# Transformer block with convolution branch, then two attention and retention layers

A Trainium2 kernel in raw Bass, and a series of changes to it. Each change is traced through the code, then its result is given.

Activations stay in SBUF while weights pass through as numbered units: `act` and `dve` split each one into `w_hi` and `w_lo`, and `pe` multiplies the two parts into the PSUM banks `main` and `aux`. In each of the last two layers a loop of 32 units carries 64 slots, two per unit, in which attention and then retention steps are interleaved on `pe`, `act` and `dve`. Retention slot `r` is slot `s - 43`: scores, decay, mixing, and a normalisation of each head that sums squares into `aux[3]`, takes a reciprocal and a root in `r_tok`, spreads the factor through `diagonal`, and scales `rq`. Counting semaphores such as `ret_summed`, `ret_inverted` and `v_ready` order the engines, and the V tiles that `turn_v` transposes share `aux[3]` with the normalisation.

## The inputs

The reference program's inputs, by name, type and shape:

~~~text
x: float32 [1, 512, 1024]
mix_norm: float32 [1, 1024]
w_in: float32 [1, 1024, 4352]
b_in: float32 [1, 4352]
sinks: float32 [1, 8]
conv_w: float32 [1, 3, 512]
w_attn_branch: float32 [1, 512, 1024]
w_conv_branch: float32 [1, 512, 1024]
w_out: float32 [1, 1024, 1024]
ffn_norm: float32 [1, 1024]
w_up: float32 [1, 1024, 5632]
ffn_conv_w: float32 [1, 3, 5632]
w_down: float32 [1, 2816, 1024]
final_norm: float32 [1024]
positions_2: int32 [512]
norm_gain_2: float32 [2, 1024]
w_in_2: float32 [2, 1024, 4096]
w_out_2: float32 [2, 1024, 1024]
rel_bias_2: float32 [2, 8, 513]
final_gain_2: float32 [1024]
~~~

## The kernel

This version passes the check below. Parts that the changes do not touch are left out, as marked.

~~~python
from contextlib import ExitStack
import numpy as np
import concourse.bass as bass
from concourse import mybir
F32 = mybir.dt.float32
F32R = mybir.dt.float32r
I32 = mybir.dt.int32
ALU = mybir.AluOpType
ACT = mybir.ActivationFunctionType
P = 128
SEQ = 512
NB = SEQ // P
D = 1024
KT = D // P
D_FF = 2816
FT = D_FF // P
BAND = 639
MASKED = -1e30
NO_MAX = -3e38
EPS1, EPS2 = 1e-5, 1e-6
RET_HEADS, RET_DIM = 4, 128
IN1, BRANCH, OUT1, UP, DOWN = 0, 34, 42, 50, 94
IN2, OUT2, LAYER_UNITS = 116, 148, 40
UNITS = IN2 + 2 * LAYER_UNITS
LAYERS = 2
IN1_TILES = [0, 1, 2, 3, 4, 5, 6, 7, 10, 11, 14, 15, 8, 9, 12, 13, 16, 17] + list(range(18, 34))
IN2_PANELS = [256 * i for i in list(range(6)) + list(range(8, 14)) + [6, 7, 14, 15]]
DOWN_ORDER = [0, 2, 1, 3, 4, 6, 5, 7]
C_BIN, C_MIX, C_FFN, C_FIN, C_GAIN, C_FGAIN, C_CONV = 0, 34, 42, 50, 58, 74, 82
N_COLS = 94
def emptied(u):
    return u + 1 if u < DOWN else u - IN2 + DOWN + 8 + 1
# ... lines 33 to 45 left out
def two_pi_parts(scale):
    rest, parts = 2 * np.pi * scale, []
    for _ in range(5):
        unit = 2.0 ** (np.floor(np.log2(rest)) - 8)
        part = np.floor(rest / unit) * unit
        parts.append(float(part))
        rest -= part
    return parts
# ... lines 54 to 57 left out
):
    constants = nc.inline_tensor(shape_constants(), name="shape_constants")
    constants = constants if isinstance(constants, bass.AP) else constants.ap()
    band_rows = nc.dram_tensor("band_rows", (16, BAND + 1), F32, kind="Internal").ap()
    base = (nc.sbuf_base + 63) // 64 * 64
    K = 1024
    placed = [base]
    def keep(name, shape, dt):
        size = int(np.prod(shape[1:])) * 4
        t = nc.alloc_sbuf_tensor_at(name, shape, dt, offset=placed[0])
        placed[0] += (size + 31) // 32 * 32
        return t
# ... lines 70 to 95 left out
    def at(name, shape, dt, kb):
        size = int(np.prod(shape[1:])) * 4
        end = region + int(kb * K) + size
        assert end <= 229344, (name, end - 229344)
        return nc.alloc_sbuf_tensor_at(name, shape, dt, offset=region + int(kb * K))
# ... lines 101 to 154 left out
    main = [nc.alloc_psum_tensor(f"main{i}", [P, SEQ], F32) for i in range(4)]
    aux = [nc.alloc_psum_tensor(f"aux{i}", [P, SEQ], F32) for i in range(4)]
    def sem(name):
        return nc.alloc_semaphore(name)
# ... lines 159 to 225 left out
    ret_root_ready = sem("ret_root_ready")
    ret_diagonal = sem("ret_diagonal")
    ret_spread = sem("ret_spread")
    ret_normed = sem("ret_normed")
# ... lines 230 to 243 left out
        def __init__(self, engine, semaphore):
            self.engine, self.semaphore, self.n = engine, semaphore, 0
        def then(self, instruction):
            self.n += 1
            instruction.then_inc(self.semaphore, 1)
        def settle(self):
            self.engine.wait_ge(self.semaphore, self.n)
    def tile_rows(w, k0, kn, c0, cn):
        return w[k0 * P:(k0 + kn) * P, c0:c0 + cn].rearrange("(k p) c -> p k c", p=P)
    def first_slot(u):
        return 2 * (u - 18)
    def att_step(i):
        return i // NB, i % NB
# ... lines 257 to 260 left out
        def panel(n, first, second):
            if n >= 2:
                sp.wait_ge(lo_ready, 2 * n - 2)
            sp.dma_start(raw[:, n % 2, 0:4, :], first).then_inc(raw_loaded[n % 2], 16)
            sp.dma_start(raw[:, n % 2, 4:8, :], second).then_inc(raw_loaded[n % 2], 16)
        def projection(n, w, c0):
            panel(n, tile_rows(w, 0, 4, c0, 256), tile_rows(w, 4, 4, c0, 256))
# ... lines 268 to 303 left out
    def _(pe):
        def products(u, bank, rows, right_hi, right_lo, first, last, waits=None):
            for j, r in enumerate(rows):
                if waits:
                    waits(j)
                hi, lo = w_hi[:, u % 4, r, :], w_lo[:, u % 4, r, :]
                pe.matmul(bank, hi, right_hi[j], start=first and j == 0, stop=False)
                pe.matmul(bank, hi, right_lo[j], start=False, stop=False)
                done = pe.matmul(bank, lo, right_hi[j], start=False, stop=last and j == len(rows) - 1)
            return done
        def operands_wait(u):
            pe.wait_ge(lo_ready, u + 1)
            if u >= 4:
                pe.wait_ge(bank_empty, emptied(u - 4))
        def project(u, phase, order=tuple(range(KT)), middle=None, hi=x_hi, lo=x_lo, ready=x_ready,
# ... lines 319 to 321 left out
            def tile_wait(j):
                if wait:
                    pe.wait_ge(ready, KT * phase + j + 1)
            for part in range(2):
                some = order[4 * part:4 * part + 4]
                done = products(u, bank, some, [hi[:, k, :] for k in some], [lo[:, k, :] for k in some],
                                part == 0, part == 1, lambda j, part=part: tile_wait(4 * part + j))
                if part == 0 and middle:
                    middle()
            done.then_inc(unit_done, 1)
        def sum_tokens(column, squared):
            for b in range(NB):
                done = pe.matmul(aux[3][:, column + b:column + b + 1], squared[:, b * P:(b + 1) * P],
                                 mean[:, 0:1], start=True, stop=True)
            return done
        def sum_norm(count, norms=1):
            pe.wait_ge(sq_added, count)
            for which in range(norms):
                done = sum_tokens(NB * which, sum_sq[:, which, :])
            done.then_inc(norm_summed, 1)
        def spread_factor(index):
            pe.wait_ge(diagonal_ready, index + 1)
            if index == 3:
                pe.wait_ge(factor_ready, 3)
            pe.matmul(aux[3][:], ones[:], diagonal[:].rearrange("p b s -> p (b s)"),
                      start=True, stop=True).then_inc(factor_spread, 1)
        def turn_v(source, index, bank):
            for b in range(NB):
                done = pe.transpose(bank[:, b * P:(b + 1) * P], source[:, b * P:(b + 1) * P], ident[:])
            done.then_inc(v_turned, 1)
        def mix(i, step, blocks, value, turned):
            pe.wait_ge(turned_ready, 2 * i + 2)
            if i >= 1:
                pe.wait_ge(mixed_read, i)
            for half in range(2):
                for j, kb in enumerate(blocks):
                    done = pe.matmul(aux[3][:, half * P:(half + 1) * P], value(kb),
                                     turned[:, half, j * P:(j + 1) * P],
                                     start=j == 0, stop=j == len(blocks) - 1)
            done.then_inc(mixed, 1)
        def turn(i, half, n, soft):
            pe.wait_ge(probs_ready, 2 * i + half + 1)
            if 2 * i + half >= 1:
                pe.wait_ge(turned_ready, 2 * i + half)
            for j in range(n):
                done = pe.transpose(aux[2][:, j * P:(j + 1) * P], soft[:, i % 2, half, j * P:(j + 1) * P],
                                    ident[:])
            done.then_inc(probs_turned, 1)
        def score(i, query, key, n):
            for half in range(2):
                if i >= 1:
                    pe.wait_ge(peaked, 2 * i - 1 + half)
                rows = slice(64 * half, 64 * half + 64)
                pe.matmul(aux[half][:, 0:n * P], query[rows], key[rows], start=True, stop=True)\
                    .then_inc(scored, 1)
        def attention_slot(s, first, blocks, query, key, value, soft, turned):
            if 2 <= s < 18:
                mix(first + s - 2, s - 2, blocks(s - 2), value(s - 2), turned)
            if 1 <= s < 17:
                turn(first + s - 1, 0, len(blocks(s - 1)), soft)
            if s < 16:
                score(first + s, query(s), key(s), len(blocks(s)))
            if 1 <= s < 17:
                turn(first + s - 1, 1, len(blocks(s - 1)), soft)
# ... lines 386 to 403 left out
        def slot1(s):
            attention_slot(s, 0, blocks1, query1, key1, value1, soft1, turned1)
# ... lines 406 to 416 left out
            if u == 1:
                spread_factor(0)
            if u == 6:
                pe.wait_ge(biased, 6)
                turn_v(v_raw, 0, aux[3])
        for u in range(BRANCH, OUT1):
            operands_wait(u)
            if u == BRANCH:
                pe.wait_ge(attn_ready, 4)
                pe.wait_ge(conv_ready, 4)
                pe.wait_ge(mixed_read, 16)
            products(u, main[u % 4][:], range(4), [attn_hi[:, k, :] for k in range(4)],
                     [attn_lo[:, k, :] for k in range(4)], True, True)
            products(u, aux[u % 4][:], range(4, 8), [conv_hi[:, k, :] for k in range(4)],
                     [conv_lo[:, k, :] for k in range(4)], True, True).then_inc(unit_done, 1)
        for u in range(OUT1, UP):
            project(u, 0, hi=merged_hi, lo=merged_lo, ready=merged_ready, wait=u == OUT1)
        for u in range(UP, DOWN):
            project(u, 1, wait=u == UP)
            if u == UP:
                sum_norm(2 * KT)
            if u == UP + 1:
                spread_factor(1)
        for u in range(DOWN, IN2):
            panel, c = divmod(u - DOWN, 2)
            pe.wait_ge(lo_ready, u + 1)
            for j in (2 * panel, 2 * panel + 1):
                half, k = j // 11, 2 * (j % 11)
                if half == 1 and k == 0 and c == 0:
                    pe.wait_ge(bank_empty, emptied(DOWN - 1))
                pe.wait_ge(g_ready, k + 2)
                for ch in range(2):
                    bank = (main if half else aux)[2 * c + ch][:]
                    done = products(u, bank, [4 * (j % 2) + ch, 4 * (j % 2) + 2 + ch],
                                    [g_hi[:, k, :], g_hi[:, k + 1, :]], [g_lo[:, k, :], g_lo[:, k + 1, :]],
                                    k == 0, k == FT - 2)
            done.then_inc(unit_done, 1)
        blocks2 = lambda s: list(range(s % NB + 1))
        query2 = lambda s: q2[:, s // NB, (s % NB) * P:(s % NB + 1) * P]
        key2 = lambda s: k2[:, s // NB, 0:(s % NB + 1) * P]
        value2 = lambda s: (lambda kb: v2[:, kb, s // NB * P:(s // NB + 1) * P])
        for layer in range(LAYERS):
            u0 = IN2 + LAYER_UNITS * layer
            def slot2(s, layer=layer):
                attention_slot(s, 16 + 16 * layer, blocks2, query2, key2, value2, soft2, turned2)
            def ret_mix(r, layer=layer):
                n = 16 * layer + r
                head, j = divmod(r, NB)
                pe.wait_ge(ret_decayed, n + 1)
                if j == 0:
                    if n:
                        pe.wait_ge(ret_read, 4 * layer + head)
                    pe.wait_ge(v_ready, 1 + 8 * layer + 4 + head + 1)
                pe.matmul(aux[2][:, j * P:SEQ], rv[:, j, head * P:(head + 1) * P],
                          decayed[:, r % 2, 0:SEQ - j * P], start=j == 0, stop=j == NB - 1,
                          skip_group_check=True).then_inc(ret_mixed, 1)
            def ret_slot(r, layer=layer):
                n = 16 * layer + r
                if 1 <= r <= 16:
                    ret_mix(r - 1)
                if r >= 6 and (r - 6) % 4 == 0:
                    head = (r - 6) // 4
                    pe.wait_ge(ret_squared, 4 * layer + head + 1)
                    if head:
                        pe.wait_ge(ret_normed, 4 * layer + head)
                    sum_tokens(0, squares[:, head % 2, :]).then_inc(ret_summed, 1)
                if r >= 8 and (r - 8) % 4 == 0:
                    pe.wait_ge(ret_diagonal, 4 * layer + (r - 8) // 4 + 1)
                    pe.matmul(aux[3][:], ones[:], diagonal[:].rearrange("p b s -> p (b s)"),
                              start=True, stop=True).then_inc(ret_spread, 1)
                if r < 16:
                    head, j = divmod(r, NB)
                    if n >= 2:
                        pe.wait_ge(ret_decayed, n - 1)
                    if j == 0:
                        pe.wait_ge(rotated, 8 * layer + 4 + head + 1)
                    pe.matmul(aux[r % 2][:, 0:SEQ - j * P], rk[:, head, j * P:(j + 1) * P],
                              rq[:, head, j * P:SEQ], start=True, stop=True).then_inc(ret_scored, 1)
            for i in range(32):
                u = u0 + i
                def slot(s, i=i, layer=layer):
                    if s % 2 == 0 and 9 <= s // 2 <= 12 or s % 2 == 0 and 21 <= s // 2 <= 24:
                        t = s // 2 - 9 if s // 2 <= 12 else s // 2 - 21 + 4
                        pe.wait_ge(bank_empty, emptied(u0 + s // 2 - 1))
                        if t == 4:
                            pe.wait_ge(mixed_read, 16 * (layer + 2))
                        if t != 0:
                            pe.wait_ge(v_ready, 1 + 8 * layer + t)
                        turn_v(v2_raw[:, (s // 2 - 1) % 2, :], t, aux[3])
                    if s == 24:
                        pe.wait_ge(masked, layer + 1)
                    if 24 <= s < 42:
                        if s == 26:
                            pe.wait_ge(v_ready, 1 + 8 * layer + 4)
                        slot2(s - 24)
                    if s >= 43:
                        if s == 49:
                            pe.wait_ge(v_ready, 1 + 8 * layer + 8)
                        ret_slot(s - 43)
                order = tuple(DOWN_ORDER) if layer == 0 else tuple(range(KT))
                project(u, 2 + layer, order=order, wait=i == 0, middle=lambda i=i: slot(2 * i))
                slot(2 * i + 1)
                if i == 0:
                    sum_norm((3 + layer) * KT, 2 - layer)
                if i == 1:
                    spread_factor(2 + 2 * layer)
                if i == 2 and layer == 0:
                    spread_factor(3)
            for i in range(8):
                project(u0 + 32 + i, layer, hi=y_hi, lo=y_lo, ready=y_ready, wait=i == 0)
                if layer == LAYERS - 1 and i >= 1:
                    turn_out = i - 1
                    pe.wait_ge(scaled_ready, turn_out + 1)
                    if turn_out >= 2:
                        pe.wait_ge(out_copied, turn_out - 1)
                    for b in range(NB):
                        done = pe.transpose(aux[turn_out % 2][:, b * P:(b + 1) * P],
                                            scaled[:, turn_out % 2, b * P:(b + 1) * P], ident[:])
                    done.then_inc(out_turned, 1)
        pe.wait_ge(scaled_ready, KT)
        pe.wait_ge(out_copied, KT - 2)
        for b in range(NB):
            done = pe.transpose(aux[1][:, b * P:(b + 1) * P], scaled[:, 1, b * P:(b + 1) * P], ident[:])
        done.then_inc(out_turned, 1)
        sum_norm(5 * KT)
    @block.scalar
    def _(act):
        steps = Steps(act, scalar_step)
        act.dma_start(x_rows[:], x[0].rearrange("(b p) d -> p b d", p=P)).then_inc(x_loaded, 16)
        rows = lambda v: v.rearrange("(t p) -> t p", p=P)
        act.dma_start(vec_rows[C_BIN:C_MIX, :], rows(b_in[0])).then_inc(vec_loaded, 16)
        act.dma_start(vec_rows[C_MIX:C_FFN, :], rows(mix_norm[0])).then_inc(vec_loaded, 16)
        act.dma_start(vec_rows[C_FFN:C_FIN, :], rows(ffn_norm[0])).then_inc(vec_loaded, 16)
        act.dma_start(vec_rows[C_FIN:C_GAIN, :], rows(final_norm)).then_inc(vec_loaded, 16)
        act.dma_start(vec_rows[C_GAIN:C_FGAIN, :],
                      norm_gain_2.rearrange("l (t p) -> (l t) p", p=P)).then_inc(vec_loaded, 16)
        act.dma_start(vec_rows[C_FGAIN:C_CONV, :], rows(final_gain_2)).then_inc(vec_loaded, 16)
        act.dma_start(vec_rows[C_CONV:N_COLS, :],
                      conv_w[0].rearrange("j (t p) -> (j t) p", p=P)).then_inc(vec_loaded, 16)
        act.dma_start(tap_rows[:], ffn_conv_w[0].rearrange("j (t c) -> (j t) c", c=P)
                      .rearrange("(a p) c -> p a c", a=2)).then_inc(vec_loaded, 16)
        act.dma_start(sink_cols[:], sinks.to_broadcast((P, 8))).then_inc(vec_loaded, 16)
        act.dma_start(bias_rows[:], rel_bias_2.rearrange("l h r -> (l h) r")).then_inc(bias_loaded, 16)
        act.dma_start(consts[:], constants[:, RET_HEADS * SEQ:RET_HEADS * SEQ + 2])\
            .then_inc(const_loaded, 16)
        def split(u):
            if u >= UNITS:
                return
            n = u // 2
            act.wait_ge(raw_loaded[n % 2], 32 * (n // 2 + 1))
            if u >= 4:
                act.wait_ge(unit_done, u - 3)
            act.activation(w_hi[:, u % 4, :, :], raw[:, n % 2, :, (u % 2) * P:(u % 2 + 1) * P],
                           ACT.Copy).then_inc(hi_ready, 1)
        def input_tile(n, k, gain, two=False):
            act.activation(x_hi[:, k, :], h[:, k, :], ACT.Copy, scale=gain).then_inc(x_hi_ready, 1)
            square(n, k, two)
        def square(n, k, two=False):
            if n >= 1:
                act.wait_ge(sq_added, n)
            if two:
                act.activation(squares[:, 1, :], h[:, k, :], ACT.Square,
                               scale=cols[:, C_FIN + k:C_FIN + k + 1])
            act.activation(squares[:, 0, :], h[:, k, :], ACT.Square).then_inc(sq_ready, 1)
        def norm_root(index, norms):
            act.wait_ge(norm_inverted, index + 1)
            act.activation(r_tok[:, 0:norms, :], r_tok[:, 0:norms, :], ACT.Sqrt).then_inc(root_ready, 1)
        def spread(index, target):
            act.wait_ge(factor_spread, index + 1)
            act.activation(target[:], aux[3][:], ACT.Copy).then_inc(factor_ready, 1)
# ... lines 587 to 597 left out
        def copy_turned(i, half, n, turned):
            act.wait_ge(probs_turned, 2 * i + half + 1)
            if i >= 1:
                act.wait_ge(mixed, i)
            act.activation(turned[:, half, 0:n * P], aux[2][:, 0:n * P], ACT.Copy)\
                .then_inc(turned_ready, 1)
        def attention_slot(s, first, blocks, soft, turned, sink):
            if 1 <= s < 17:
                copy_turned(first + s - 1, 0, blocks(s - 1), turned)
            if s < 16:
                exps(first + s, blocks(s), soft, sink(s))
            if 1 <= s < 17:
                copy_turned(first + s - 1, 1, blocks(s - 1), turned)
# ... lines 611 to 613 left out
        for k in range(KT):
            act.wait_ge(h_ready, k + 1)
            input_tile(k, k, cols[:, C_MIX + k:C_MIX + k + 1])
        norm_root(0, 1)
        spread(0, factor)
        blocks1 = lambda s: min(s % NB + 1, 2)
        def slot1(s):
            attention_slot(s, 0, blocks1, soft1, turned1, lambda s: 2 * (s // NB))
        def attn_round(t):
            act.wait_ge(mixed_read, 4 * t + 4)
            act.activation(attn_hi[:, t, :], q1[:, t, :], ACT.Copy).then_inc(attn_hi_ready, 1)
        for u in range(IN1, BRANCH):
# ... lines 626 to 657 left out
            if 18 <= u < 27:
                slot1(first_slot(u) + 1)
                if u % 2 == 1 and u >= 21:
                    attn_round((u - 21) // 2)
            if u == 27:
                attn_round(3)
        for u in range(BRANCH, OUT1):
            m = u - BRANCH
            for g in range(2):
                tile = 8 * g + m
                if g == 0 and u == BRANCH:
                    act.wait_ge(bank_empty, BRANCH)
                done = act.activation(gates[:, tile, :], gates[:, tile, :], ACT.Sigmoid,
# ... lines 671 to 676 left out
        for u in range(OUT1, UP):
            m = u - OUT1
            act.wait_ge(unit_done, u + 1)
            split(u + 4)
            act.wait_ge(bank_empty, u + 1)
            input_tile(KT + m, m, cols[:, C_FFN + m:C_FFN + m + 1])
        norm_root(1, 1)
        for u in range(UP, DOWN):
            i, part = divmod(u - UP, 4)
            act.wait_ge(unit_done, u + 1)
            split(u + 4)
            if u == UP:
                spread(1, factor)
            tile = 2 * i + part % 2 + (FT if part >= 2 else 0)
            act.wait_ge(bank_empty, u + 1)
            target = (gate_y if part < 2 else val_y)[:, part % 2, :]
            act.activation(target, up_in[:, u % 2, 2:SEQ + 2], ACT.Copy,
                           scale=taps[:, 88 + tile:89 + tile]).then_inc(conv_started, 1)
            act.wait_ge(up_made, u - UP + 1)
            if part < 2:
                act.activation(target, target, ACT.Silu).then_inc(silu_ready, 1)
            else:
                k = 2 * i + part - 2
                act.wait_ge(g_made, k + 1)
                act.activation(g_hi[:, k, :], target, ACT.Copy).then_inc(g_hi_ready, 1)
        act.wait_ge(g_ready, FT)
        act.dma_start(turns_i[:], positions_2.rearrange("(a s) -> a s", a=1).to_broadcast((P, SEQ)))\
            .then_inc(pos_loaded, 16)
        for u in range(DOWN, IN2):
            act.wait_ge(unit_done, u + 1)
            split(u + 4)
            if u == DOWN + 7:
                act.wait_ge(angle_ready, 2)
                act.activation(sin_t[:], sin_t[:], ACT.Sin).then_inc(rotary_ready, 1)
                act.activation(cos_t[:], cos_t[:], ACT.Sin).then_inc(rotary_ready, 1)
            panel, c = divmod(u - DOWN, 2)
            if panel in (5, 10):
                for ch in range(2):
                    n = (0 if panel == 5 else 4) + 2 * c + ch
                    k = DOWN_ORDER[n]
                    act.wait_ge(bank_empty, DOWN + n + 1)
                    input_tile(2 * KT + n, k, gg[:, k:k + 1], two=True)
        blocks2 = lambda s: s % NB + 1
        for layer in range(LAYERS):
            u0 = IN2 + LAYER_UNITS * layer
            def slot2(s, layer=layer):
                attention_slot(s, 16 + 16 * layer, blocks2, soft2, turned2, lambda s: None)
            def ret_norm(head, layer=layer):
                act.wait_ge(ret_read, 4 * layer + head + 1)
                act.activation(squares[:, head % 2, :], rq[:, head, :], ACT.Square)\
                    .then_inc(ret_squared, 1)
            def ret_root(head, layer=layer):
                act.wait_ge(ret_inverted, 4 * layer + head + 1)
                act.activation(r_tok[:, 0, :], r_tok[:, 0, :], ACT.Sqrt).then_inc(ret_root_ready, 1)
            def slot(s, layer=layer):
                if 24 <= s < 42:
                    slot2(s - 24)
                r = s - 43
                if 4 <= r <= 16 and r % 4 == 0:
                    ret_norm(r // 4 - 1)
                if r >= 7 and (r - 7) % 4 == 0:
                    ret_root((r - 7) // 4)
            act.wait_ge(unit_done, u0)
            if layer == 0:
                act.wait_ge(band_stored, 16)
            src = bass.AP(band_rows.tensor, 8 * layer * (BAND + 1), [[1, P], [BAND + 1, 8], [1, SEQ]])
            act.dma_start(rel[:], src).then_inc(rel_loaded, 16)
            if layer == 0:
                act.dma_start(decay[:].rearrange("p h s -> p (h s)"),
                              constants[:, 0:RET_HEADS * SEQ]).then_inc(decay_loaded, 16)
            for i in range(32):
                u = u0 + i
                slot(2 * i)
                if i != 0:
                    act.wait_ge(unit_done, u + 1)
                    split(u + 4)
                if i == 0:
                    act.wait_ge(unit_done, u + 1)
                    split(u + 4)
                    norm_root(2 + layer, 2 - layer)
                    spread(2 + 2 * layer, factor)
                    if layer == 0:
                        spread(3, swapped)
                if 9 <= i <= 12 or 21 <= i <= 24:
                    t = i - 9 if i <= 12 else i - 21
                    act.wait_ge(v_turned, 1 + 8 * layer + (t if i <= 12 else 4 + t) + 1)
                    target = (v2 if i <= 12 else rv)[:, :, t * P:(t + 1) * P]
                    act.activation(target, aux[3][:].rearrange("p (b d) -> p b d", b=NB), ACT.Copy)\
                        .then_inc(v_ready, 1)
                if 12 <= i < 20:
                    act.wait_ge(bank_empty, emptied(u))
                    if layer or i > 12:
                        act.wait_ge(rotated, 8 * layer + i - 12)
                    act.activation(swapped[0:64, :], straight[64:128, :], ACT.Copy)
                    act.activation(swapped[64:128, :], straight[0:64, :], ACT.Copy)\
                        .then_inc(swap_ready, 1)
                slot(2 * i + 1)
                if i >= 24:
                    n = 8 * layer + i - 24
                    act.wait_ge(bank_empty, emptied(u))
                    act.activation(gate2[:, u % 4, :], gate2[:, u % 4, :], ACT.Silu)\
                        .then_inc(silu_ready, 1)
                if i >= 25:
                    t = i - 25
                    act.wait_ge(y_made, 8 * layer + t + 1)
                    act.activation(y_hi[:, t, :], gate2[:, (u - 1) % 4, :], ACT.Copy)\
                        .then_inc(y_hi_ready, 1)
            act.wait_ge(y_made, 8 * layer + 8)
            act.activation(y_hi[:, 7, :], gate2[:, (u0 + 31) % 4, :], ACT.Copy).then_inc(y_hi_ready, 1)
            for i in range(8):
                u = u0 + 32 + i
                act.wait_ge(unit_done, u + 1)
                split(u + 4)
                act.wait_ge(bank_empty, emptied(u))
                n = (3 + layer) * KT + i
                if layer < LAYERS - 1:
                    input_tile(n, i, cols[:, C_GAIN + KT + i:C_GAIN + KT + i + 1])
                else:
                    square(n, i)
                    if i >= 1:
                        act.wait_ge(out_turned, i)
                        act.activation(out_rows[:, :, (i - 1) * P:i * P],
                                       aux[(i - 1) % 2][:].rearrange("p (b d) -> p b d", b=NB), ACT.Copy)\
                            .then_inc(out_copied, 1)
        act.wait_ge(out_turned, KT)
        act.activation(out_rows[:, :, (KT - 1) * P:], aux[1][:].rearrange("p (b d) -> p b d", b=NB),
                       ACT.Copy).then_inc(out_copied, 1)
        norm_root(4, 1)
    @block.vector
    def _(dve):
        steps = Steps(dve, vector_step)
        def split(u):
            if u >= UNITS:
                return
            n = u // 2
            dve.wait_ge(hi_ready, u + 1)
            if u >= 4:
                dve.wait_ge(unit_done, u - 3)
            dve.tensor_tensor(w_lo[:, u % 4, :, :], raw[:, n % 2, :, (u % 2) * P:(u % 2 + 1) * P],
                              w_hi[:, u % 4, :, :].bitcast(F32), ALU.subtract).then_inc(lo_ready, 1)
        def input_rest(n, k, gain):
            dve.wait_ge(x_hi_ready, n + 1)
            dve.scalar_tensor_tensor(x_lo[:, k, :], h[:, k, :], gain, x_hi[:, k, :].bitcast(F32),
                                     ALU.mult, ALU.subtract).then_inc(x_ready, 1)
        def invert_norm(index, eps, two=False):
            dve.wait_ge(norm_summed, index + 1)
            steps.then(dve.tensor_scalar(r_tok[:, 0, :], aux[3][:, 0:NB], eps, None, ALU.add))
            steps.settle()
            if two:
                steps.then(dve.scalar_tensor_tensor(r_tok[:, 1, :], r_tok[:, 0, :], EPS2,
                                                    aux[3][:, NB:2 * NB], ALU.mult, ALU.add))
                steps.settle()
            norms = slice(0, 2 if two else 1)
            dve.reciprocal(r_tok[:, norms, :], r_tok[:, norms, :]).then_inc(norm_inverted, 1)
        def make_diagonal(which):
            for b in range(NB):
                done = dve.tensor_scalar(diagonal[:, b, :], ident[:], r_tok[:, which, b:b + 1], None,
                                         ALU.mult)
            done.then_inc(diagonal_ready, 1)
        def apply_factor(u, target, scale=None):
            if scale is None:
                dve.tensor_tensor(target, main[u % 4][:], factor[:], ALU.mult).then_inc(bank_empty, 1)
            else:
                dve.scalar_tensor_tensor(target, main[u % 4][:], scale, factor[:], ALU.mult, ALU.mult)\
                    .then_inc(bank_empty, 1)
# ... lines 842 to 853 left out
        def read_mixed(i, t, b, target):
            dve.wait_ge(mixed, i + 1)
            for half in range(2):
                rows = slice(64 * half, 64 * half + 64)
                done = dve.tensor_copy(target[rows, t, b * P:(b + 1) * P],
                                       aux[3][rows, half * P:(half + 1) * P])
            done.then_inc(mixed_read, 1)
# ... lines 861 to 906 left out
        def attn_rest(t):
            dve.wait_ge(attn_hi_ready, t + 1)
            dve.tensor_tensor(attn_lo[:, t, :], q1[:, t, :], attn_hi[:, t, :].bitcast(F32),
                              ALU.subtract).then_inc(attn_ready, 1)
# ... lines 911 to 935 left out
        for u in range(IN1, BRANCH):
# ... lines 937 to 948 left out
            if 18 <= u < 27:
                slot1(first_slot(u) + 1)
                if u % 2 == 1 and u >= 21:
                    attn_rest((u - 21) // 2)
            if u == 27:
# ... lines 954 to 970 left out
        def add_residual(u, k, bank):
            dve.tensor_tensor(h[:, k, :], bank, h[:, k, :], ALU.add).then_inc(bank_empty, 1)
# ... lines 973 to 1026 left out
                dve.wait_ge(const_loaded, 16)
                steps.then(dve.tensor_copy(angle[:], turns_i[:]))
                steps.settle()
                steps.then(dve.tensor_scalar(angle[:], angle[:], consts[:, 0:1], None, ALU.mult))
            elif step < 4:
                take_turns((2.0 ** 18, 2.0 ** 9, 1.0)[step - 1])
            else:
                steps.settle()
                steps.then(dve.tensor_scalar(angle[:], angle[:], float(np.float32(3.1415925)),
                                             float(np.float32(-3.1415925)), ALU.min, ALU.max))
                steps.settle()
                dve.tensor_scalar(sin_t[:], angle[:], consts[:, 1:2], None, ALU.mult)\
                    .then_inc(angle_ready, 1)
                steps.then(dve.tensor_scalar(turns_f[:], angle[:], -1.0, None, ALU.mult))
                steps.settle()
                steps.then(dve.tensor_tensor(turns_f[:], turns_f[:], angle[:], ALU.max))
                steps.settle()
                dve.tensor_scalar(cos_t[:], turns_f[:], -1.0, float(np.float32(np.pi / 2)),
                                  ALU.mult, ALU.add).then_inc(angle_ready, 1)
        for u in range(DOWN, IN2):
            dve.wait_ge(unit_done, u + 1)
            split(u + 4)
            panel, c = divmod(u - DOWN, 2)
            if DOWN + 2 <= u < DOWN + 7:
                rotary_step(u - DOWN - 2)
            if panel in (5, 10):
                for ch in range(2):
                    n = (0 if panel == 5 else 4) + 2 * c + ch
                    add_residual(u, DOWN_ORDER[n], (aux if panel == 5 else main)[2 * c + ch][:])
                for ch in range(2):
                    n = (0 if panel == 5 else 4) + 2 * c + ch
                    k = DOWN_ORDER[n]
                    dve.wait_ge(bank_empty, DOWN + n + 1)
                    input_rest(2 * KT + n, k, gg[:, k:k + 1])
        for layer in range(LAYERS):
            u0 = IN2 + LAYER_UNITS * layer
            def slot2(s, layer=layer):
                i = 16 + 16 * layer + s
                t, b = divmod(s, NB)
                if s < 16:
                    soften(i, b + 1, lambda half: rel[:, 2 * t + half, (b + 1) * P - 1::-1], 1.0,
                           lambda half: NO_MAX, soft2)
                if 2 <= s < 18:
                    read_mixed(i - 2, (s - 2) // NB, (s - 2) % NB, q2)
                if s < 16:
                    normalise(i, b + 1, soft2, False)
            def ret_slot(r, layer=layer):
                n = 16 * layer + r
                if r < 16:
                    head, j = divmod(r, NB)
                    dve.wait_ge(ret_scored, n + 1)
                    if r >= 2:
                        dve.wait_ge(ret_mixed, n - 1)
                    width = SEQ - j * P
                    dve.tensor_tensor(decayed[:, r % 2, 0:width], aux[r % 2][:, 0:width],
                                      decay[:, head, 0:width], ALU.mult).then_inc(ret_decayed, 1)
                if r >= 4 and r % 4 == 0 and r <= 16:
                    head = r // 4 - 1
                    dve.wait_ge(ret_mixed, 16 * layer + r)
                    dve.tensor_copy(rq[:, head, :], aux[2][:]).then_inc(ret_read, 1)
                if r >= 6 and (r - 6) % 4 == 0:
                    head = (r - 6) // 4
                    dve.wait_ge(ret_summed, 4 * layer + head + 1)
                    steps.then(dve.tensor_scalar(r_tok[:, 0, :], aux[3][:, 0:NB], 8.0, EPS2,
                                                 ALU.mult, ALU.add))
                    steps.settle()
                    dve.reciprocal(r_tok[:, 0, :], r_tok[:, 0, :]).then_inc(ret_inverted, 1)
                if r >= 7 and (r - 7) % 4 == 0:
                    head = (r - 7) // 4
                    dve.wait_ge(ret_root_ready, 4 * layer + head + 1)
                    for b in range(NB):
                        done = dve.tensor_scalar(diagonal[:, b, :], ident[:], r_tok[:, 0, b:b + 1], None,
                                                 ALU.mult)
                    done.then_inc(ret_diagonal, 1)
                if r >= 8 and (r - 8) % 4 == 0:
                    head = (r - 8) // 4
                    dve.wait_ge(ret_spread, 4 * layer + head + 1)
                    dve.tensor_tensor(rq[:, head, :], aux[3][:], rq[:, head, :], ALU.mult)\
                        .then_inc(ret_normed, 1)
            def slot(s):
                if 24 <= s < 42:
                    if s == 24:
                        dve.wait_ge(masked, layer + 1)
                    slot2(s - 24)
                if s >= 43:
                    if s == 43 and layer == 0:
                        dve.wait_ge(decay_loaded, 16)
                    ret_slot(s - 43)
            def gate_tile(t, u, layer=layer):
                dve.wait_ge(silu_ready, 2 * 11 + 8 * layer + t + 1)
                source = q2[:, t, :] if t < 4 else rq[:, t - 4, :]
                if t >= 4:
                    dve.wait_ge(ret_normed, 4 * layer + t - 3)
                dve.tensor_tensor(gate2[:, u % 4, :], gate2[:, u % 4, :], source, ALU.mult)\
                    .then_inc(y_made, 1)
            def gate_rest(t, u, layer=layer):
                dve.wait_ge(y_hi_ready, 8 * layer + t + 1)
                dve.tensor_tensor(y_lo[:, t, :], gate2[:, u % 4, :], y_hi[:, t, :].bitcast(F32),
                                  ALU.subtract).then_inc(y_ready, 1)
            for i in range(32):
                u = u0 + i
                slot(2 * i)
                dve.wait_ge(unit_done, u + 1)
                split(u + 4)
                if i == 0:
                    invert_norm(2 + layer, EPS2 if layer else EPS1, two=layer == 0)
                    dve.wait_ge(root_ready, 3 + layer)
                    make_diagonal(1 - layer)
                    dve.wait_ge(factor_ready, 3 + 2 * layer)
                    if layer == 0:
                        make_diagonal(0)
                        dve.wait_ge(factor_ready, 4)
                if i < 4:
                    apply_factor(u, q2[:, i, :], 0.125)
                elif i < 8:
                    apply_factor(u, k2[:, i - 4, :])
                elif i < 12 or 20 <= i < 24:
                    if i in (10, 11, 20, 21, 22, 23):
                        dve.wait_ge(v_turned, 1 + 8 * layer + (i - 9 if i < 12 else {20: 3, 21: 4}.get(i, i - 17)))
                    apply_factor(u, v2_raw[:, i % 2, :])
                elif i < 20:
                    n = 8 * layer + i - 12
                    if n == 0:
                        dve.wait_ge(rotary_ready, 2)
                    if n:
                        dve.wait_ge(rotated, n)
                    apply_factor(u, straight[:])
                    dve.wait_ge(bank_empty, emptied(u))
                    dve.wait_ge(swap_ready, n + 1)
                    dve.tensor_tensor(straight[:], straight[:], cos_t[:], ALU.mult)\
                        .then_inc(straight_ready, 1)
                else:
                    if i >= 28:
                        dve.wait_ge(y_ready, 8 * layer + i - 27)
                    apply_factor(u, gate2[:, u % 4, :])
                if layer == 0 and 2 <= i < 10:
                    k = i - 2
                    if k == 0:
# ... lines 1165 to 1200 left out
    def _(pool):
# ... lines 1202 to 1216 left out
        def add_squares(n, which, first):
            target = sum_sq[:, which, :]
            if first:
                return pool.tensor_copy(target, squares[:, which, :])
            return pool.tensor_tensor(target, target, squares[:, which, :], ALU.add)
        def gather(n0, norms_read, two=False):
            for k in range(KT):
                pool.wait_ge(sq_ready, n0 + k + 1)
                if k == 0 and norms_read:
                    pool.wait_ge(norm_summed, norms_read)
                if two:
                    steps.then(add_squares(n0 + k, 1, k == 0))
                if k:
                    pool.wait_ge(sq_added, n0 + k)
                add_squares(n0 + k, 0, k == 0).then_inc(sq_added, 1)
                if two:
                    steps.settle()
# ... lines 1234 to 1253 left out
_INS = ["x", "mix_norm", "w_in", "b_in", "sinks", "conv_w", "w_attn_branch", "w_conv_branch", "w_out",
        "ffn_norm", "w_up", "ffn_conv_w", "w_down", "final_norm", "positions_2", "norm_gain_2",
        "w_in_2", "w_out_2", "rel_bias_2", "final_gain_2"]
_OUT = ((1, 512, 1024), "float32")
def kernel(**inputs):
# ... lines 1259 to 1264 left out
    for name in _INS:
        a = _np.ascontiguousarray(inputs[name])
        arrays[f"in_{name}_dram"] = a
        args.append(nc.dram_tensor(f"in_{name}_dram", a.shape, _mybir.dt.from_np(a.dtype),
                                   kind="ExternalInput").ap())
    shape, dtype = _OUT
    args.append(nc.dram_tensor("out_dram", shape, _mybir.dt.from_np(_np.dtype(dtype)),
# ... lines 1272 to 1276 left out
~~~

## The check

Each version is built for the chip and then run in the instruction-level simulator with its race detector on. The run must end, and the outputs must be finite and agree with the reference within bounds. A version can fail by a data race (a PSUM bank conflict among them), a semaphore race, a deadlock, NaN or inf, wrong values, a read of memory that it has not written, or a refusal by the build. The simulator fills memory that was never written with NaN and refuses most reads of bytes that still belong to an earlier tile.

## Change 1, to the kernel above

~~~diff
--- before.py
+++ after.py
@@ -480,8 +480,8 @@
                     if head:
                         pe.wait_ge(ret_normed, 4 * layer + head)
                     sum_tokens(0, squares[:, head % 2, :]).then_inc(ret_summed, 1)
-                if r >= 8 and (r - 8) % 4 == 0:
-                    pe.wait_ge(ret_diagonal, 4 * layer + (r - 8) // 4 + 1)
+                if r >= 7 and (r - 7) % 4 == 0:
+                    pe.wait_ge(ret_diagonal, 4 * layer + (r - 7) // 4 + 1)
                     pe.matmul(aux[3][:], ones[:], diagonal[:].rearrange("p b s -> p (b s)"),
                               start=True, stop=True).then_inc(ret_spread, 1)
                 if r < 16:
@@ -509,7 +509,7 @@
                         if s == 26:
                             pe.wait_ge(v_ready, 1 + 8 * layer + 4)
                         slot2(s - 24)
-                    if s >= 43:
+                    if 43 <= s < 63:
                         if s == 49:
                             pe.wait_ge(v_ready, 1 + 8 * layer + 8)
                         ret_slot(s - 43)
@@ -734,8 +734,8 @@
                 r = s - 43
                 if 4 <= r <= 16 and r % 4 == 0:
                     ret_norm(r // 4 - 1)
-                if r >= 7 and (r - 7) % 4 == 0:
-                    ret_root((r - 7) // 4)
+                if 6 <= r <= 18 and (r - 6) % 4 == 0:
+                    ret_root((r - 6) // 4)
             act.wait_ge(unit_done, u0)
             if layer == 0:
                 act.wait_ge(band_stored, 16)
@@ -1084,22 +1084,22 @@
                     head = r // 4 - 1
                     dve.wait_ge(ret_mixed, 16 * layer + r)
                     dve.tensor_copy(rq[:, head, :], aux[2][:]).then_inc(ret_read, 1)
-                if r >= 6 and (r - 6) % 4 == 0:
-                    head = (r - 6) // 4
+                if 5 <= r <= 17 and (r - 5) % 4 == 0:
+                    head = (r - 5) // 4
                     dve.wait_ge(ret_summed, 4 * layer + head + 1)
                     steps.then(dve.tensor_scalar(r_tok[:, 0, :], aux[3][:, 0:NB], 8.0, EPS2,
                                                  ALU.mult, ALU.add))
                     steps.settle()
                     dve.reciprocal(r_tok[:, 0, :], r_tok[:, 0, :]).then_inc(ret_inverted, 1)
-                if r >= 7 and (r - 7) % 4 == 0:
-                    head = (r - 7) // 4
+                if 6 <= r <= 18 and (r - 6) % 4 == 0:
+                    head = (r - 6) // 4
                     dve.wait_ge(ret_root_ready, 4 * layer + head + 1)
                     for b in range(NB):
                         done = dve.tensor_scalar(diagonal[:, b, :], ident[:], r_tok[:, 0, b:b + 1], None,
                                                  ALU.mult)
                     done.then_inc(ret_diagonal, 1)
-                if r >= 8 and (r - 8) % 4 == 0:
-                    head = (r - 8) // 4
+                if 7 <= r <= 19 and (r - 7) % 4 == 0:
+                    head = (r - 7) // 4
                     dve.wait_ge(ret_spread, 4 * layer + head + 1)
                     dve.tensor_tensor(rq[:, head, :], aux[3][:], rq[:, head, :], ALU.mult)\
                         .then_inc(ret_normed, 1)
~~~

In the retention normalisation, the reciprocal and diagonal on `dve`, `ret_root` on `act`, and the spreading matmul and scaling of `rq` each move one slot earlier, while `sum_tokens` stays put. Two things are to be checked: whether `pe` can reach `ret_summed` without anything `dve` issues after its earlier wait, and whether all four heads still signal `ret_normed` with `pe` stopping before slot 63.

`dve` waits for `ret_summed` at `r` of 5, 9, 13 and 17; `pe` issues `sum_tokens` at 6, 10, 14 and 18. At `r` of 6 in layer 0, `ret_mix(5)` asks for `ret_decayed` 6, and `dve` issues that sixth product at the top of `ret_slot(5)`, ahead of its wait. `ret_squared` comes from `act` at 4, 8, 12 and 16. Later heads also need `ret_normed` of the head before, which `dve` signals at 7, 11 and 15, ahead of its waits at 9, 13 and 17. `v_ready` 9, awaited at `s == 49`, comes from `act`, so the last V tile has left `aux[3]`. Nothing `pe` needs lies behind the wait.

`ret_root` at 6 waits for `ret_inverted` from 5, and the diagonal at 6 waits for `ret_root_ready`. `pe` spreads at 7, 11, 15 and 19, which are slots 50, 54, 58 and 62, all inside `43 <= s < 63`. `dve` scales in the same four slots, so `ret_normed` rises by four per layer. The next head's sum waits for it before writing `aux[3]`.

Verdict: it passes the check.

Result: the version passed the check.

## Change 2, on top of change 1

~~~diff
--- before.py
+++ after.py
@@ -474,8 +474,8 @@
                 n = 16 * layer + r
                 if 1 <= r <= 16:
                     ret_mix(r - 1)
-                if r >= 6 and (r - 6) % 4 == 0:
-                    head = (r - 6) // 4
+                if r >= 5 and (r - 5) % 4 == 0:
+                    head = (r - 5) // 4
                     pe.wait_ge(ret_squared, 4 * layer + head + 1)
                     if head:
                         pe.wait_ge(ret_normed, 4 * layer + head)
~~~

The `pe` engine issues `sum_tokens` for each retention head one slot earlier, at `r` of 5, 9, 13 and 17. Two things are to be checked: whether `ret_squared` for each head can be reached without work that `pe` issues after the sum, and whether the last V tile that `turn_v` puts in `aux[3]` has been copied out before `sum_tokens` writes there.

`act` squares each head in `ret_norm` at `r` of 4, 8, 12 and 16, after `ret_read`, which `dve` signals there once `ret_mixed` reaches 4, 8, 12 or 16 in layer 0. Those counts come from `ret_mix(r - 1)` in `pe`'s same slots, ahead of the sums at 5, 9, 13 and 17. `ret_squared` is reachable.

Slot 48 is `r` of 5. There `pe` waits for `v_ready` 8, and `turn_v` fills `aux[3]` with tile 7. In the same slot `ret_mix(4)` asks for `v_ready` 7, not 9, and `sum_tokens` writes `aux[3][:, 0:4]`. The wait for 9 stands at `s == 49`.

`act` copies the tile after `unit_done` of that unit; `dve` reads `aux[3][:, 0:NB]` on `ret_summed` 1, ahead of its own `unit_done` wait. No semaphore orders these reads, and the Trainium skill's page "PSUM — Partial Sum Buffer" counts two reads of one bank and quadrant as a collision: a data race. Four tile columns are also overwritten, but `unit_done` orders that write before the copy, so it only spoils values compared after the run.

Verdict: it fails with a data race.

Result: the version failed with a data race.

~~~text
PsumBankConflict: PSUM bank conflict (core 0): Activation READ(aux3) and the earlier DVE READ(aux3) both use PSUM bank 7, partitions 0-31, and nothing orders them: the earlier instruction is DVE instruction #938 and engine Activation is only synchronized with DVE instructions through #936. Two engines may not access one 2048-byte PSUM bank within the same 32-partition quadrant at the same time, reads included and whether or not their bytes overlap (here partitions 0-127 on DVE and 0-127 on Activation): the bank is one single-ported RAM per partition and the hardware does not arbitrate. On trn2 the NEFF runs to completion and NRT reports TRAINIUM_NC_ERROR_TYPE_PSUM_COLLISION (NRT_EXEC_COMPLETED_WITH_ERR, code 1004), a colliding read can return corrupted data and a colliding Activation or DVE write is mostly dropped; measured for every pairing of a PE write, an Activation read or write and a DVE read or write in one block, clean across quadrants and across banks. Order the two with a semaphore wait, or put them on different banks. (neuron-cc's scheduler fences such pairs, in a pass concourse does not run; Tile serializes the accesses to each PSUM bank.)
[cut]
~~~

## Change 3, to the kernel above

~~~diff
--- before.py
+++ after.py
@@ -751,9 +751,10 @@
                     act.wait_ge(unit_done, u + 1)
                     split(u + 4)
                 if i == 0:
+                    if layer == 1:
+                        norm_root(3, 1)
                     act.wait_ge(unit_done, u + 1)
                     split(u + 4)
-                    norm_root(2 + layer, 2 - layer)
                     spread(2 + 2 * layer, factor)
                     if layer == 0:
                         spread(3, swapped)
~~~

In each layer's first unit on `act`, `norm_root` after `split(u + 4)` is removed, and `norm_root(3, 1)` is called before the `unit_done` wait in layer 1 only. Two things are to be checked: whether layer 0 still gets the root and the `root_ready` count that `dve` awaits, and whether `norm_inverted` in layer 1 can arrive before `act` issues that `split`.

`dve` in unit 116 runs `split(120)`, then `invert_norm`, then `dve.wait_ge(root_ready, 3 + layer)`, which is 3 in layer 0. In the lines printed `root_ready` is raised only in `norm_root`, and `act` has called it as `norm_root(0, 1)` and `norm_root(1, 1)`, so the count is 2. With `if layer == 1:` layer 0 has no call, and its `r_tok` gets no root.

After its split `act` enters `spread(2 + 2 * layer, factor)` and waits for `factor_spread` 3. That comes from `spread_factor(2)` on `pe`, which waits for `diagonal_ready` 3. `make_diagonal(1 - layer)` would supply it, but it stands behind `dve`'s wait for `root_ready`. The next `norm_root` on `act` is in layer 1, behind this `spread`. `dve`, `pe` and `act` wait in a ring: a deadlock.

Layer 1 holds a second circle. `norm_root(3, 1)` needs `norm_inverted` 4, which `dve` signals after `split(160)`; that needs `hi_ready` 161, from the split `act` issues after the root. Layer 0 stops first.

Verdict: it deadlocks.

Result: the version deadlocked.

~~~text
DeadlockException: Deadlock detected!
simulate(): machine quiescent with 20 timeline(s) still parked — deadlock:
  core 0 I-10557: parked on SemWait { wait: SyncWait { sync_type: semaphore, id: 125, ant_name: Some("root_ready"), wait_mode: sem_ge_imm, wait_value: Some(3), wait_reg: None }, receive_overhead_ns: 7 }
  core 0 I-10558: parked on DeviceAcquire { device: Engine { engine: DVE, component: WAIT_STAGE }, role: OTHER, parts: DeviceParts { mask: 65535, mode: 0 } }
  core 0 I-10559: parked on DeviceAcquire { device: Engine { engine: DVE, component: WAIT_STAGE }, role: OTHER, parts: DeviceParts { mask: 65535, mode: 0 } }
  core 0 I-10560: parked on DeviceAcquire { device: Engine { engine: DVE, component: WAIT_STAGE }, role: OTHER, parts: DeviceParts { mask: 65535, mode: 0 } }
[cut]
~~~

## Change 4, to the kernel above

~~~diff
--- before.py
+++ after.py
@@ -1084,8 +1084,8 @@
                     head = r // 4 - 1
                     dve.wait_ge(ret_mixed, 16 * layer + r)
                     dve.tensor_copy(rq[:, head, :], aux[2][:]).then_inc(ret_read, 1)
-                if r >= 6 and (r - 6) % 4 == 0:
-                    head = (r - 6) // 4
+                if 5 <= r <= 17 and (r - 5) % 4 == 0:
+                    head = (r - 5) // 4
                     dve.wait_ge(ret_summed, 4 * layer + head + 1)
                     steps.then(dve.tensor_scalar(r_tok[:, 0, :], aux[3][:, 0:NB], 8.0, EPS2,
                                                  ALU.mult, ALU.add))
~~~

The `dve` engine waits for `ret_summed` and takes each retention head's reciprocal one slot earlier, at `r` of 5, 9, 13 and 17, with the other steps unmoved. Two things are to be checked: whether `r_tok` is free of the previous head's readers when it is rewritten, and whether `pe` can reach `sum_tokens` in its following slot without anything `dve` issues after that wait.

`dve` rewrites `r_tok[:, 0, :]` for head h at `r` of 5 + 4h. The previous head's readers, `ret_root` and the diagonal, stand at 3 + 4h. `pe` issues the sum for head h only after `ret_normed` for head h - 1; that scaling waits for `ret_spread`, which follows `ret_diagonal`, which follows `ret_root_ready`. Both readers are done when `ret_summed` arrives. Head 0 follows the layer norm's `make_diagonal` in unit 0, closed by the wait on `factor_ready`.

At `r` of 5 `dve` waits in slot 48, and `pe` sums in slot 49. `ret_mix(5)` asks for `ret_decayed` 6 in layer 0, which `dve` issues at the top of `ret_slot(5)`, before the wait. `ret_squared` 1 and `v_ready` 9 come from `act`, and the `ret_read` 1 that `act` awaits for the first comes from `dve`'s slot 47. The sums at 10, 14 and 18 need `ret_normed` 1, 2 and 3, signalled by `dve` at 8, 12 and 16, before its waits at 9, 13 and 17. `operands_wait(u)` needs `lo_ready` and `bank_empty` from `dve`'s unit u - 4. No circle forms.

Verdict: it passes the check.

Result: the version passed the check.
